# A change to a kernel

A Trainium2 kernel in Tile for eight cores. Each change is traced through the code before it is run; then its result is given, and at the end why.

## The reference

~~~python
import math
import jax, jax.numpy as jnp
from jax import lax
import numpy as np
D_MODEL = 1024
BATCH = 1
SEQ = 2048
DEPTH = 1
CHUNK = 64
MIX_WIDTH = D_MODEL
ATTN_WIDTH = MIX_WIDTH // 2
SGU_WIDTH = MIX_WIDTH - ATTN_WIDTH
HEAD_DIM = 64
N_HEADS = ATTN_WIDTH // HEAD_DIM
KV_HEADS = 2
GQA_GROUP = N_HEADS // KV_HEADS
WINDOW = 128
WINDOW_CHUNKS = WINDOW // CHUNK
ROPE_THETA = 10000.0
SGU_BLOCK = 128
SGU_GROUPS = 4
SGU_GROUP_DIM = SGU_WIDTH // SGU_GROUPS
Q_DIM = N_HEADS * HEAD_DIM
KV_DIM = KV_HEADS * HEAD_DIM
IN_DIM = Q_DIM + 2 * KV_DIM + 2 * SGU_WIDTH
D_FF = int(math.ceil((8 * D_MODEL / 3) / 256) * 256)
NORM_EPS = 1e-6
NEG_INF = -1e30
kernel_name = "hymba_swa_sink_gmlp_sandwich_block"
def rms_norm(x, g):
    xf = x.astype(jnp.float32)
    y = xf * lax.rsqrt(jnp.mean(xf * xf, axis=-1, keepdims=True) + NORM_EPS)
    return (y * g.astype(jnp.float32)).astype(x.dtype)
def layer_norm(x, g, b):
    xf = x.astype(jnp.float32)
    mu = jnp.mean(xf, axis=-1, keepdims=True)
    var = jnp.mean(jnp.square(xf - mu), axis=-1, keepdims=True)
    y = (xf - mu) * lax.rsqrt(var + NORM_EPS)
    return (y * g.astype(jnp.float32) + b.astype(jnp.float32)).astype(x.dtype)
def rope_tables(seq_len, dtype):
    inv_freq = 1.0 / (ROPE_THETA ** (jnp.arange(0, HEAD_DIM, 2, dtype=jnp.float32) / HEAD_DIM))
    pos = jnp.arange(seq_len, dtype=jnp.float32)
    ang = pos[:, None] * inv_freq[None, :]
    return jnp.cos(ang).astype(dtype), jnp.sin(ang).astype(dtype)
def apply_rope(t, cos, sin):
    t1, t2 = jnp.split(t, 2, axis=-1)
    c = cos[None, :, None, :]
    s = sin[None, :, None, :]
    return jnp.concatenate([t1 * c - t2 * s, t2 * c + t1 * s], axis=-1)
def chunk_window(t):
    parts = []
    for s in range(WINDOW_CHUNKS - 1, -1, -1):
        if s == 0:
            parts.append(t)
        else:
            shifted = jnp.pad(t, ((0, 0), (s, 0), (0, 0), (0, 0), (0, 0)))[:, :-s]
            parts.append(shifted)
    return jnp.concatenate(parts, axis=2)
def window_sink_attention(q, k, v, sinks):
    B, S = q.shape[0], q.shape[1]
    n_chunks = S // CHUNK
    W = WINDOW_CHUNKS * CHUNK
    qc = q.reshape(B, n_chunks, CHUNK, KV_HEADS, GQA_GROUP, HEAD_DIM)
    kw = chunk_window(k.reshape(B, n_chunks, CHUNK, KV_HEADS, HEAD_DIM))
    vw = chunk_window(v.reshape(B, n_chunks, CHUNK, KV_HEADS, HEAD_DIM))
    scale = 1.0 / math.sqrt(HEAD_DIM)
    scores = jnp.einsum('bnqkgd,bnjkd->bnkgqj', qc, kw).astype(jnp.float32) * scale
    key_chunk = jnp.arange(n_chunks)[:, None] - (WINDOW_CHUNKS - 1 - jnp.arange(W) // CHUNK)[None, :]
    valid = (key_chunk >= 0)[None, :, None, None, None, :]
    scores = jnp.where(valid, scores, NEG_INF)
    sink = jnp.broadcast_to(
        sinks.astype(jnp.float32).reshape(KV_HEADS, GQA_GROUP)[None, None, :, :, None, None],
        scores.shape[:-1] + (1,))
    probs = jax.nn.softmax(jnp.concatenate([scores, sink], axis=-1), axis=-1)[..., :-1]
    out = jnp.einsum('bnkgqj,bnjkd->bnqkgd', probs.astype(v.dtype), vw)
    return out.reshape(B, S, N_HEADS * HEAD_DIM)
def spatial_gating(u, v, ln_g, ln_b, w_s, b_s):
    B, S = u.shape[0], u.shape[1]
    n_blocks = S // SGU_BLOCK
    vn = layer_norm(v, ln_g, ln_b).reshape(B, n_blocks, SGU_BLOCK, SGU_GROUPS, SGU_GROUP_DIM)
    pos_chunk = jnp.arange(SGU_BLOCK) // CHUNK
    mask = (pos_chunk[:, None] >= pos_chunk[None, :]).astype(w_s.dtype)
    w_masked = w_s * mask[None]
    gate = jnp.einsum('gij,bnjgc->bnigc', w_masked, vn) + jnp.transpose(b_s)[None, None, :, :, None]
    return u * gate.reshape(B, S, SGU_WIDTH)
def swiglu(h, w_gate, w_up, w_down):
    return (jax.nn.silu(h @ w_gate) * (h @ w_up)) @ w_down
def setup_float32(seed: int = 0) -> dict:
    key = jax.random.key(0)
    ks = jax.random.split(key, 18)
    f32 = jnp.float32
    def gain(k, n):
        return 1.0 + 0.05 * jax.random.normal(k, (DEPTH, n), f32)
    return {
        "x": jax.random.normal(ks[0], (BATCH, SEQ, D_MODEL), f32),
        "norm_mix_pre": gain(ks[1], D_MODEL),
        "norm_mix_post": gain(ks[2], D_MODEL),
        "w_in": jax.random.normal(ks[3], (DEPTH, D_MODEL, IN_DIM), f32) * D_MODEL ** -0.5,
        "attn_sinks": 0.5 * jax.random.normal(ks[4], (DEPTH, N_HEADS), f32),
        "sgu_ln_g": gain(ks[5], SGU_WIDTH),
        "sgu_ln_b": 0.02 * jax.random.normal(ks[6], (DEPTH, SGU_WIDTH), f32),
        "sgu_w": jax.random.normal(ks[7], (DEPTH, SGU_GROUPS, SGU_BLOCK, SGU_BLOCK), f32) * SGU_BLOCK ** -0.5,
        "sgu_b": 1.0 + 0.1 * jax.random.normal(ks[8], (DEPTH, SGU_GROUPS, SGU_BLOCK), f32),
        "norm_out_attn": gain(ks[9], ATTN_WIDTH),
        "norm_out_sgu": gain(ks[10], SGU_WIDTH),
        "w_out": jax.random.normal(ks[11], (DEPTH, MIX_WIDTH, D_MODEL), f32) * MIX_WIDTH ** -0.5,
        "norm_ffn_pre": gain(ks[12], D_MODEL),
        "norm_ffn_post": gain(ks[13], D_MODEL),
        "w_gate": jax.random.normal(ks[14], (DEPTH, D_MODEL, D_FF), f32) * D_MODEL ** -0.5,
        "w_up": jax.random.normal(ks[15], (DEPTH, D_MODEL, D_FF), f32) * D_MODEL ** -0.5,
        "w_down": jax.random.normal(ks[16], (DEPTH, D_FF, D_MODEL), f32) * D_FF ** -0.5,
    }
def reference_float32(x, norm_mix_pre, norm_mix_post, w_in, attn_sinks, sgu_ln_g, sgu_ln_b,
              sgu_w, sgu_b, norm_out_attn, norm_out_sgu, w_out, norm_ffn_pre,
              norm_ffn_post, w_gate, w_up, w_down):
    B, S, _ = x.shape
    cos, sin = rope_tables(S, x.dtype)
    for l in range(DEPTH):
        h = rms_norm(x, norm_mix_pre[l])
        z = h @ w_in[l]
        o1 = Q_DIM
        o2 = o1 + KV_DIM
        o3 = o2 + KV_DIM
        o4 = o3 + SGU_WIDTH
        q = apply_rope(z[..., :o1].reshape(B, S, N_HEADS, HEAD_DIM), cos, sin)
        k = apply_rope(z[..., o1:o2].reshape(B, S, KV_HEADS, HEAD_DIM), cos, sin)
        v = z[..., o2:o3].reshape(B, S, KV_HEADS, HEAD_DIM)
        a_out = window_sink_attention(q, k, v, attn_sinks[l])
        g_in = jax.nn.gelu(z[..., o3:], approximate=False)
        s_out = spatial_gating(g_in[..., :SGU_WIDTH], g_in[..., SGU_WIDTH:],
                               sgu_ln_g[l], sgu_ln_b[l], sgu_w[l], sgu_b[l])
        mix = jnp.concatenate([rms_norm(a_out, norm_out_attn[l]),
                               rms_norm(s_out, norm_out_sgu[l])], axis=-1) @ w_out[l]
        x = x + rms_norm(mix, norm_mix_post[l])
        f = swiglu(rms_norm(x, norm_ffn_pre[l]), w_gate[l], w_up[l], w_down[l])
        x = x + rms_norm(f, norm_ffn_post[l])
    return x
_drawn_inputs = setup_float32
def setup_float32(seed=0):
    import zlib
    import numpy as np
    out = dict(_drawn_inputs(seed))
    spreads = {}
    factors = {'attn_sinks': 8.0, 'sgu_ln_g': 3.015, 'sgu_ln_b': 7.019}
    for name, (base, spread) in spreads.items():
        noise = np.random.default_rng([zlib.crc32(name.encode()), seed]).standard_normal(out[name].shape)
        drawn = base * np.exp(spread * noise) if base else spread * noise
        out[name] = __import__('jax').numpy.asarray(drawn.astype(out[name].dtype))
    for name, factor in factors.items():
        out[name] = (out[name] * factor).astype(out[name].dtype)
    return out
def setup_inputs():
    return {k: jnp.asarray(v).astype(jnp.bfloat16) for k, v in setup_float32(0).items()}
def reference(**inputs):
    out = reference_float32(**{k: v.astype(jnp.float32) for k, v in inputs.items()})
    return jax.tree.map(lambda v: v.astype(jnp.bfloat16), out)
~~~

## The kernel

This version passes the check below.

~~~python
import contextlib
import ml_dtypes
import numpy as np
import concourse.bass as bass
import concourse.tile as tile
from concourse import mybir
from concourse.masks import make_identity
from concourse.libnrt import (
    PhysicalAddress,
    get_dma_mask_from_physical,
    logical_to_physical_core_id,
)
BF = mybir.dt.bfloat16
F32 = mybir.dt.float32
AF = mybir.ActivationFunctionType
ALU = mybir.AluOpType
AX = mybir.AxisListType
D = 1024
FF = 2816
NFF = FF // 128
EPS = 1e-6
POOL = mybir.EngineType.Pool
SP = mybir.EngineType.SP
def input_shard_spec():
    return {"x": (None, ("core_a", "core_b", "hbm"), None)}
def _tables():
    pos = np.arange(2048).astype(np.float32)
    inv = (1.0 / (np.float32(10000.0) ** (np.arange(0, 64, 2, dtype=np.float32) / np.float32(64)))).astype(np.float32)
    ang = pos[:, None] * inv[None, :]
    c, s = np.cos(ang), np.sin(ang)
    mask = np.zeros((2048, 1), np.float32)
    mask[0:128] = -1e30
    return np.concatenate([c, -s, s, mask], axis=1).astype(ml_dtypes.bfloat16)
def kernel(tc, ins, outs):
    nc = tc.nc
    out = outs[0]
    x = ins["x"][0]
    def kview(name):
        return ins[name][0].rearrange("(k p) n -> p k n", p=128)
    w_in, w_out, w_gate, w_up, w_down = map(kview, ("w_in", "w_out", "w_gate", "w_up", "w_down"))
    tbl = nc.inline_tensor(_tables(), name="ropetbl")
    indt = nc.inline_tensor(np.kron(np.eye(4), np.ones((1, 128))).astype(ml_dtypes.bfloat16), name="indtbl")
    with contextlib.ExitStack() as es_:
        cp = es_.enter_context(tc.sbuf_pool(name="const", bufs=1))
        wp = es_.enter_context(tc.sbuf_pool(name="wring", bufs=10))
        ap_ = es_.enter_context(tc.sbuf_pool(name="acts", bufs=2))
        sm = es_.enter_context(tc.sbuf_pool(name="small", bufs=2))
        mmp = es_.enter_context(tc.psum_pool(name="mm", bufs=6))
        tpp = es_.enter_context(tc.psum_pool(name="tp", bufs=2))
        def mm():
            return mmp.tile([128, 512], F32, name="mm", tag="mm")
        at = mm
        def tp():
            return tpp.tile([128, 8, 128], BF, name="tp", tag="tp")
        es_.enter_context(tc.manual_schedule(engines={mybir.EngineType.PE, mybir.EngineType.Activation, POOL, mybir.EngineType.DVE}))
        ident = cp.tile([128, 128], BF, name="ident")
        gpre = cp.tile([8, 128], BF, name="gpre")
        nc.scalar.dma_start(gpre[:], ins["norm_mix_pre"][0].rearrange("(r c) -> r c", c=128))
        make_identity(nc, ident[:])
        prow = cp.tile([24, 128], BF, name="prow")
        for (nm, lo, n) in (("norm_ffn_pre", 0, 8), ("norm_out_attn", 8, 4), ("norm_out_sgu", 12, 4),
                            ("norm_ffn_post", 16, 8)):
            nc.gpsimd.dma_start(prow[lo:lo + n, :], ins[nm][0].rearrange("(r c) -> r c", c=128))
        sinkb = cp.tile([128, 8], BF, name="sinkb")
        nc.gpsimd.dma_start(sinkb[:], ins["attn_sinks"][0:1, :].to_broadcast([128, 8]))
        wq2 = [wp.tile([128, 4096], BF, name="w", tag="w") for _ in range(2)]
        wq4 = [w[:, 0:3072].rearrange("p (k n) -> p k n", n=768) for w in wq2]
        wqkv = [wq4[k // 4][:, k % 4, :] for k in range(8)]
        def qload(eng, k0, k1):
            eng.dma_start(wq4[k0 // 4][:, k0 % 4:k0 % 4 + k1 - k0, :], w_in[:, k0:k1, 0:768])
        xt = [ap_.tile([128, D], BF, name=f"x{t}", tag=f"x{t}", bufs=1) for t in range(2)]
        nc.sync.dma_start(xt[0][:], x[128:256, :])
        qload(nc.sync, 0, 1)
        qload(nc.sync, 1, 2)
        qload(nc.sync, 2, 4)
        nc.sync.dma_start(xt[1][:], x[0:128, :])
        qload(nc.sync, 4, 6)
        qload(nc.sync, 6, 8)
        pid = nc.sync.partition_id()
        cs2 = cp.tile([128, 2, 97], BF, name="cs2")
        nc.sync.dma_start(cs2[:], tbl[bass.ds(pid * 256, 256), :].rearrange("(t p) c -> p t c", p=128))
        cs = [cs2[:, 1, :], cs2[:, 0, :]]
        def wload(src, k0, k1, c0, c1, step=8):
            w = wp.tile([128, 4096], BF, name="w", tag="w")
            n = c1 - c0
            v = w[:, 0:(k1 - k0) * n].rearrange("p (k n) -> p k n", n=n)
            for k in range(k0, k1, step):
                e = min(k1, k + step)
                nc.sync.dma_start(v[:, k - k0:e - k0, :], src[:, k:e, c0:c1])
            return v
        def bload(name, n):
            t_ = cp.tile([128, n], BF, name=name + "_b")
            nc.sync.dma_start(t_[:], ins[name][0:1, :].to_broadcast([128, n]))
            return t_
        wv = wload(w_in, 0, 8, 1280, 1792, 4)
        sw = cp.tile([128, 4, 128], BF, name="sw")
        nc.sync.dma_start(sw[:], ins["sgu_w"][0].rearrange("g i j -> i g j"))
        wu = wload(w_in, 0, 8, 768, 1280, 2)
        lng = bload("sgu_ln_g", 512)
        bl = cp.tile([36, 128], BF, name="bl")
        br = cp.tile([36, 512], BF, name="br")
        ind = cp.tile([4, 512], BF, name="ind")
        lnb4 = cp.tile([4, 512], BF, name="lnb4")
        nc.gpsimd.memset(bl[:], 0.0)
        nc.gpsimd.memset(br[:], 0.0)
        nc.gpsimd.dma_start(bl[0:4, :], ins["sgu_b"][0])
        nc.gpsimd.dma_start(br[0:4, :], indt[:, :])
        nc.gpsimd.dma_start(ind[:], indt[:, :])
        nc.gpsimd.dma_start(lnb4[:], ins["sgu_ln_b"][0:1, :].to_broadcast([4, 512]))
        wo = [wload(w_out, 0, 4, 0, 1024, 1)]
        gpm = bload("norm_mix_post", D)
        wo.append(wload(w_out, 4, 8, 0, 1024, 1))
        mhalf = cp.tile([128, 1], F32, name="mhalf")
        nc.vector.memset(mhalf[:], -0.5)
        epst = cp.tile([128, 1], F32, name="epst")
        nc.vector.memset(epst[:], EPS)
        dummy = cp.tile([128, 1], F32, name="dummy")
        nc.scalar.activation(dummy[:], mhalf[:], AF.Exp)
        wz = cp.tile([128, 512], BF, name="wz")
        nc.vector.memset(wz[:], 0.0)
        def keep_warm(n):
            pz = mm()
            for i in range(n):
                nc.tensor.matmul(pz[:], wz[:, 0:128], wz[:], start=True, stop=True)
        keep_warm(5)
        ones64 = cp.tile([128, 64], BF, name="ones64")
        nc.gpsimd.memset(ones64[:], 1.0)
        def rstd_from(a, b=None, np_=128, keep=None):
            r = sm.tile([128, 1], F32, name="rstd", tag="rstd", bufs=12)
            ms = sm.tile([128, 1], F32, name="ms", tag="ms", bufs=8) if keep is None else keep
            nc.gpsimd.tensor_scalar(ms[0:np_], a, EPS, 1.0, ALU.add, ALU.mult)
            if b is not None:
                nc.gpsimd.tensor_scalar(ms[0:np_], b, ms[0:np_], 1.0, ALU.add, ALU.mult)
            nc.gpsimd.tensor_tensor(r[0:np_], ms[0:np_], mhalf[0:np_], ALU.pow)
            return r
        def meansq(in_, n, np_=128, total=None):
            junk = sm.tile([128, D], BF, name="junk", tag="junk", bufs=1)
            s = sm.tile([128, 1], F32, name="ssq", tag="ssq", bufs=8)
            nc.scalar.activation(junk[0:np_, 0:n], in_, AF.Square, scale=float((total or n) ** -0.5), accum_out=s[0:np_])
            return s
        xT = cp.tile([128, 8, 256], BF, name="xT")
        rs = [None, None]
        xms = [cp.tile([128, 1], F32, name=f"xms{t}") for t in range(2)]
        def xnorm(src, n, idx):
            rs[idx] = rstd_from(meansq(src[:], D, n)[0:n], None, n, xms[idx])
        def xT_scalar(p, off, ks):
            for k in ks:
                nc.scalar.activation(xT[:, k, off:off + 128], p[:, k, :], AF.Copy, scale=gx[:, k:k + 1])
        def xT_vector(p, off, n, a, b):
            nc.vector.tensor_tensor(xT[:, a:b, off:off + n], p[:, a:b, 0:n],
                                    gx[:, a:b].unsqueeze(2).to_broadcast([128, b - a, n]), ALU.mult)
        def xtrans(p, src, n, ks):
            for k in ks:
                nc.tensor.transpose(p[:, k, 0:n], src[0:n, k * 128:(k + 1) * 128], ident[0:n, 0:n])
        pq, pkv = [mm(), None], [mm(), mm()]
        def proj_q(t, k):
            nc.tensor.matmul(pq[t][:], xT[:, k, 128 * t:128 * t + 128], wqkv[k][:, 0:512], start=k == 0, stop=k == 7)
        def proj_kv(t, k):
            nc.tensor.matmul(pkv[t][:, 0:256], xT[:, k, 128 * t:128 * t + 128], wqkv[k][:, 512:768], start=k == 0, stop=k == 7)
        def qkv(t, ks):
            for k in ks:
                proj_kv(t, k)
                proj_q(t, k)
        def kv_b(ks):
            for k in ks:
                proj_kv(1, k)
        def q_b(ks):
            if pq[1] is None:
                pq[1] = mm()
            for k in ks:
                proj_q(1, k)
        kT = cp.tile([128, 320], BF, name="kT")
        hk = ap_.tile([128, 128], BF, name="hk", bufs=1)
        Vw = [cp.tile([128, 2, 65], BF, name=f"Vw{i}", tag=f"Vw{i}") for i in range(4)]
        qT = [None, None]
        mixT = [ap_.tile([128, 8, 128], BF, name="mixT") for _ in range(2)]
        hT = cp.tile([128, 8, 256], BF, name="hT")
        hff = cp.tile([128, NFF, 256], BF, name="hff")
        x2 = [None, None]
        rn = {}
        def rope(src, c, n, nh, m1, m2, eng=nc.vector, part=3):
            cosb = c[0:n, 0:32].unsqueeze(1).to_broadcast([n, 2 * nh, 32])
            nsin = c[0:n, 32:64].unsqueeze(1).to_broadcast([n, nh, 32])
            psin = c[0:n, 64:96].unsqueeze(1).to_broadcast([n, nh, 32])
            s4 = src.rearrange("p (h a d) -> p h a d", a=2, d=32)
            m4 = m2.rearrange("p (h a d) -> p h a d", a=2, d=32)
            if part & 1:
                eng.tensor_tensor(m4[:, :, 0, :], s4[:, :, 1, :], nsin, ALU.mult)
                eng.tensor_tensor(m4[:, :, 1, :], s4[:, :, 0, :], psin, ALU.mult)
            if part & 2:
                eng.tensor_tensor(m1.rearrange("p (h d) -> p h d", d=32), src.rearrange("p (h d) -> p h d", d=32), cosb, ALU.mult)
        def keys_b():
            hn = ap_.tile([128, 128], BF, name="hn", bufs=1)
            nc.scalar.activation(hn[:], pkv[1][:, 0:128], AF.Copy, scale=rs[1][:])
            hm1 = ap_.tile([128, 128], BF, name="hm1", tag="hm1", bufs=3)
            hm2 = ap_.tile([128, 128], BF, name="hm2", tag="hm2", bufs=3)
            rope(hn[:], cs[1], 128, 2, hm1[:], hm2[:], nc.gpsimd)
            nc.gpsimd.tensor_tensor(hk[:], hm1[:], hm2[:], ALU.add)
        def attn_chain(t):
            u = 1 - t
            nh = 10 if t == 0 else 8
            w = 64 * nh
            if t == 0:
                ka = ap_.tile([128, 128], BF, name="ka", bufs=1)
                hm1 = ap_.tile([128, 128], BF, name="hm1", tag="hm1", bufs=3)
                hm2 = ap_.tile([128, 128], BF, name="hm2", tag="hm2", bufs=3)
                rope(pkv[0][:, 0:128], csr[0], 128, 2, hm1[:], hm2[:])
                nc.vector.tensor_tensor(ka[:], hm1[:], hm2[:], ALU.add)
                keys_b()
                for i, kv in ((3, pkv[0]), (1, pkv[1])):
                    nc.scalar.activation(Vw[i][:, :, 0:64], kv[:, 128:256].rearrange("p (g d) -> p g d", d=64),
                                         AF.Copy, scale=rs[0 if i == 3 else 1][:])
            yield "evac"
            m1 = ap_.tile([128, 512], BF, name="m1", bufs=1)
            m2 = ap_.tile([128, 512], BF, name="m2", bufs=1)
            rope(pq[t][:], csr[t], 128, 8, m1[:], m2[:], part=1)
            yield "rope0"
            rope(pq[t][:], csr[t], 128, 8, m1[:], m2[:], part=2)
            yield "rope1"
            qr = ap_.tile([128, 4, 2, 64], BF, name="qr", bufs=1)
            nc.vector.tensor_tensor(qr[:].rearrange("p j g d -> p g j d"),
                                    m1[:].rearrange("p (g j d) -> p g j d", g=2, d=64),
                                    m2[:].rearrange("p (g j d) -> p g j d", g=2, d=64), ALU.add)
            if t == 0:
                nc.gpsimd.tensor_copy(Vw[2][64:128, :, 0:64], Vw[3][0:64, :, 0:64])
                nc.gpsimd.tensor_copy(Vw[2][0:64, :, 0:64], Vw[1][64:128, :, 0:64])
                nc.gpsimd.tensor_copy(Vw[0][64:128, :, 0:64], Vw[1][0:64, :, 0:64])
            yield "rope"
            if t == 0:
                ph = tp()
                nc.tensor.transpose(ph[:, 0, :], hk[:], ident[:])
                nc.tensor.transpose(ph[:, 1, :], ka[:], ident[:])
                nc.vector.tensor_copy(kT[:, 64:320], ph[:, 0:2, :].rearrange("p a b -> p (a b)"))
                yield "kT"
            p = tp()
            for j in range(4):
                nc.tensor.transpose(p[:, j, :], qr[:, j].rearrange("p g d -> p (g d)"), ident[:])
            yield "tq"
            q_ = ap_.tile([128, 4, 128], BF, name="qT")
            if t == 0:
                nc.vector.tensor_copy(q_[:], p[:, 0:4, :])
            else:
                nc.scalar.activation(q_[:], p[:, 0:4, :], AF.Copy)
            yield "qT"
            es = sm.tile([128, 8], F32, name="es")
            pss, nbs = [], []
            for g in range(2):
                ps = at()[:].rearrange("p (j k) -> p j k", j=4)
                for j in range(4):
                    for c in range(2):
                        nc.tensor.matmul(ps[64 * c:64 * c + 64, j, :],
                                         q_[64 * g:64 * g + 64, j, 64 * c:64 * c + 64],
                                         kT[64 * g:64 * g + 64, 128 * u + 64 * c:128 * u + 64 * c + 128],
                                         start=True, stop=True)
                pss.append(ps)
                yield f"score{g}"
            for g in range(2):
                mx = sm.tile([128, 4], F32, name="mx", bufs=4)
                nc.vector.tensor_reduce(mx[:], pss[g], AX.X, ALU.max)
                yield f"mx{g}"
                nb = sm.tile([128, 4], F32, name="nb", bufs=4)
                nc.vector.scalar_tensor_tensor(nb[:], mx[:], -0.125, nsink[:, 4 * g:4 * g + 4], ALU.mult, ALU.min)
                nc.gpsimd.tensor_tensor(es[:, 4 * g:4 * g + 4], nb[:], nsink[:, 4 * g:4 * g + 4], ALU.subtract)
                nbs.append(nb)
                yield f"max{g}"
            ptp = [tp(), tp()] if t else [tp()] * 2
            pT, pbs = [], []
            for g in range(2):
                pb = ap_.tile([128, 4, 128], BF, name="pb")
                for j in range(4):
                    nc.scalar.activation(pb[:, j, :], pss[g][:, j, :], AF.Exp, scale=0.125, bias=nbs[g][:, j:j + 1])
                if g == 1:
                    nc.scalar.activation(es[:], es[:], AF.Exp)
                pbs.append(pb)
                yield f"exp{g}"
            for g in range(2):
                for j in range(4):
                    nc.tensor.transpose(ptp[g][:, 4 * g + j, :], pbs[g][:, j, :], ident[:])
                yield f"tr{g}"
                pt_ = ap_.tile([128, 4, 128], BF, name="pT")
                nc.vector.tensor_copy(pt_[:], ptp[g][:, 4 * g:4 * g + 4, :])
                pT.append(pt_)
                yield f"pt{g}"
            a = ap_.tile([128, 512], BF, name="a", tag="a", bufs=4)
            pas = []
            for g in range(2):
                pa = at()[:, 0:260].rearrange("p (j d) -> p j d", d=65)
                for j in range(4):
                    for c in range(2):
                        nc.tensor.matmul(pa[64 * c:64 * c + 64, j, :], pT[g][:, j, 64 * c:64 * c + 64],
                                         Vw[2 * u + c][:, g, :], start=True, stop=True)
                pas.append(pa)
                yield f"pv{g}"
            def a_trans():
                p = tp()
                for k in range(4):
                    nc.tensor.transpose(p[:, k, :], a[:, 128 * k:128 * k + 128], ident[:])
                nc.vector.tensor_tensor(mixT[t][:, 0:4, :], p[:, 0:4, :], gfull[:, 8:12, :], ALU.mult)
                yield "aT"
            dens = [sm.tile([128, 4], F32, name="den", bufs=4) for _ in range(2)]
            for g in range(2):
                nc.vector.tensor_tensor(dens[g][:].unsqueeze(2), pas[g][:, :, 64:65], es[:, 4 * g:4 * g + 4].unsqueeze(2), ALU.add)
            for g in range(2):
                nc.vector.reciprocal(dens[g][:], dens[g][:])
            yield "den"
            for g in range(2):
                nc.vector.tensor_tensor(a[:, 256 * g:256 * g + 256].rearrange("p (j d) -> p j d", d=64), pas[g][:, :, 0:64],
                                        dens[g][:].unsqueeze(2).to_broadcast([128, 4, 64]), ALU.mult)
            yield "aw"
            if t == 0:
                yield from a_trans()
                rn["a"] = rstd_from(meansq(a[:], 512)[:])
                yield "anorm"
                return
            else:
                s_ = sm.tile([128, 1], F32, name="ssq", tag="ssq", bufs=8)
                nc.vector.scalar_tensor_tensor(junk2[:, 0:512], a[:], 1.0 / 512, a[:], ALU.mult, ALU.mult, accum_out=s_[:])
            r = rstd_from(s_[:])
            yield "anorm"
            nc.vector.tensor_scalar(a[:], a[:], r[:], None, ALU.mult)
            yield "asc"
            yield from a_trans()
        def sgu_chain(t):
            def proj(p, w, ks):
                for k in ks:
                    nc.tensor.matmul(p[:], xT[:, k, 128 * t:128 * t + 128], w[:, k, :], start=k == 0, stop=k == 7)
            pv = mm()
            for i in range(4):
                if t == 0 and i == 0:
                    proj(pv, wv, range(1))
                    yield "v"
                proj(pv, wv, range(1 if t == 0 and i == 0 else 2 * i, 2 * i + 2))
                yield f"v{i}"
            gv = ap_.tile([128, 512], BF, name="gv", tag="gv")
            def vgelu():
                nc.scalar.activation(gv[:], pv[:], AF.Gelu, scale=rs[t][:])
            def gstats():
                st = sm.tile([128, 6], F32, name="bst")
                nc.vector.bn_stats(st[:], gv[:])
                yield "bn"
                mv = sm.tile([128, 2], F32, name="mv")
                nc.vector.bn_aggr(mv[:], st[:])
                norm.extend([mv, rstd_from(mv[:, 1:2])])
                yield "gst"
            norm = []
            pu = mm()
            for i in range(4):
                proj(pu, wu, range(2 * i, 2 * i + 2))
                yield f"u{i}"
                if (t, i) in ((0, 1), (1, 3)):
                    vgelu()
                    yield "gv"
                    yield from gstats()
            gu = ap_.tile([128, 512], BF, name="gu", tag="a", bufs=4)
            nc.scalar.activation(gu[:], pu[:], AF.Gelu, scale=rs[t][:])
            yield "gu"
            mv, r = norm
            nc.vector.scalar_tensor_tensor(gv[:], gv[:], mv[:, 0:1], lng[:], ALU.subtract, ALU.mult)
            yield "ln"
            pg = at()
            nc.tensor.matmul(pg[:], bl[:], br[:], start=True, stop=False)
            yield "gb"
            swr = ap_.tile([128, 4, 128], BF, name="swr")
            nc.vector.tensor_scalar(swr[:], swT[:], r[:], None, ALU.mult)
            yield "lw"
            for g in range(4):
                nc.tensor.matmul(pg[:, 128 * g:128 * g + 128], swr[:, g, :], gv[:, 128 * g:128 * g + 128], start=False, stop=g == 3)
            yield "gate"
            s = ap_.tile([128, 512], BF, name="s")
            nc.vector.tensor_tensor(s[:], pg[:], gu[:], ALU.mult)
            yield "smul"
            def s_trans():
                p = tp()
                for k in range(4):
                    nc.tensor.transpose(p[:, k, :], s[:, 128 * k:128 * k + 128], ident[:])
                nc.vector.tensor_tensor(mixT[t][:, 4:8, :], p[:, 0:4, :], gfull[:, 12:16, :], ALU.mult)
                yield "sT"
            if t == 0:
                rn["s"] = rstd_from(meansq(s[:], 512)[:])
                yield "snorm"
                yield from s_trans()
                return
            r = rstd_from(meansq(s[:], 512)[:])
            yield "snorm"
            nc.vector.tensor_scalar(s[:], s[:], r[:], None, ALU.mult)
            yield "ssc"
            yield from s_trans()
        def post_stats(pm, n, gain):
            y = ap_.tile([128, 512], BF, name="y", bufs=3)
            nc.vector.tensor_tensor(y[:], pm[:], gain[:, 512 * n:512 * n + 512], ALU.mult)
            return meansq(pm[:], 512, total=D), y
        def post_apply(y, r, res, dst, n):
            sl = slice(512 * n, 512 * n + 512)
            nc.vector.scalar_tensor_tensor(dst[:, sl], y[:], r[:], res[:, sl], ALU.mult, ALU.add)
        def out_chain(t):
            pm = [mm(), mm()]
            def half(n, k0, k1, grp=8):
                for k in range(k0, k1):
                    nc.tensor.matmul(pm[n][:], mixT[t][:, k, :], wo[k // 4][:, k % 4, 512 * n:512 * n + 512],
                                     start=k % grp == 0, stop=k % grp == grp - 1)
            ss, ys, qs, crs = [], [], [], []
            def cross(n):
                cr = sm.tile([128, 1], F32, name="cr", bufs=4)
                nc.vector.scalar_tensor_tensor(junk2[:, 0:512], ys[n][:], 2.0 / D, xt[t][:, 512 * n:512 * n + 512],
                                               ALU.mult, ALU.mult, accum_out=cr[:])
                crs.append(cr)
            def stats(n):
                y = ap_.tile([128, 512], BF, name="y", bufs=3)
                nc.vector.tensor_tensor(y[:], pm[n][:], gpm[:, 512 * n:512 * n + 512], ALU.mult)
                ys.append(y)
                ss.append(meansq(pm[n][:], 512, total=D))
                if n:
                    cross(0)
                qs.append(meansq(y[:], 512, total=D))
            if t == 0:
                half(0, 0, 2, 4)
                yield "o00"
                half(0, 2, 4, 4)
                yield "o0x"
                ua_ = ap_.tile([128, D], F32, name="x2")
                def evac(n):
                    e = ua_[:, 512 * n:512 * n + 512]
                    nc.scalar.activation(e, pm[n][:], AF.Copy, scale=rn["a"][:])
                    return e
                ua = [evac(0)]
                yield "e0"
                half(1, 0, 2, 4)
                yield "o10"
                half(1, 2, 4, 4)
                yield "o12"
                ua.append(evac(1))
                yield "e1"
                pm = [mm(), mm()]
                def join(n):
                    u_ = ap_.tile([128, 512], BF, name="uj", tag=f"m{n + 1}", bufs=1)
                    nc.vector.scalar_tensor_tensor(u_[:], pm[n][:], rn["s"][:], ua[n], ALU.mult, ALU.add)
                    y = ap_.tile([128, 512], BF, name="y", bufs=3)
                    nc.vector.tensor_tensor(y[:], u_[:], gpm[:, 512 * n:512 * n + 512], ALU.mult)
                    ys.append(y)
                    ss.append(meansq(u_[:], 512, total=D))
                half(0, 4, 8, 4)
                join(0)
                qs.append(meansq(ys[0][:], 512, total=D))
                yield "o01"
                half(1, 4, 8, 4)
                yield "o11"
                join(1)
                cross(0)
                qs.append(meansq(ys[1][:], 512, total=D))
            else:
                half(0, 0, 4)
                yield "o00"
                half(1, 0, 4)
                yield "o10"
                half(0, 4, 8)
                s0, y = post_stats(pm[0], 0, gpm)
                ys.append(y)
                ss.append(s0)
                qs.append(meansq(y[:], 512, total=D))
                yield "o01"
                half(1, 4, 8)
                yield "o11"
                s0, y = post_stats(pm[1], 1, gpm)
                ys.append(y)
                ss.append(s0)
                cross(0)
                qs.append(meansq(y[:], 512, total=D))
            msy = sm.tile([128, 1], F32, name="msy")
            r = rstd_from(ss[0][:], ss[1][:], keep=msy)
            cross(1)
            yield "c1"
            qs = list(zip(qs, crs))
            ts = [sm.tile([128, 1], F32, name="xsum", bufs=4) for _ in range(2)]
            rr = sm.tile([128, 1], F32, name="rr")
            nc.vector.tensor_tensor(ts[1][:], qs[0][0][:], qs[1][0][:], ALU.add)
            nc.vector.reciprocal(rr[:], msy[:])
            nc.vector.tensor_tensor(ts[0][:], qs[0][1][:], qs[1][1][:], ALU.add)
            nc.vector.tensor_scalar(ts[1][:], ts[1][:], rr[:], xms[t][:], ALU.mult, ALU.add)
            yield "xs0"
            nc.vector.tensor_scalar(ts[0][:], ts[0][:], r[:], ts[1][:], ALU.mult, ALU.add)
            nc.vector.tensor_scalar(ts[1][:], ts[0][:], EPS, None, ALU.max)
            r2 = sm.tile([128, 1], F32, name="rstd", tag="rstd", bufs=12)
            nc.gpsimd.tensor_tensor(r2[:], ts[1][:], mhalf[:], ALU.pow)
            yield "xs"
            xx = ap_.tile([128, D], F32, name="x2")
            x2[t] = xx
            def resid():
                for n in range(2):
                    post_apply(ys[n], r, xt[t], xx, n)
                    yield f"x2{n}"
            if t == 1:
                yield from resid()
                h = ap_.tile([128, D], BF, name="h", tag="h")
                nc.scalar.activation(h[:, 704:1024], xx[:, 704:1024], AF.Copy, scale=r2[:])
                for (a_, b_) in ((0, 512), (512, 704)):
                    nc.vector.tensor_scalar(h[:, a_:b_], xx[:, a_:b_], r2[:], None, ALU.mult)
                yield "hs"
                for n in range(2):
                    p = tp()
                    for k in range(4 * n, 4 * n + 4):
                        nc.tensor.transpose(p[:, k, :], h[:, 128 * k:128 * k + 128], ident[:])
                    nc.vector.tensor_tensor(hT[:, 4 * n:4 * n + 4, 128 * t:128 * t + 128], p[:, 4 * n:4 * n + 4, :],
                                            gfull[:, 4 * n:4 * n + 4, :], ALU.mult)
                    yield f"h{n}"
            else:
                dg = [ap_.tile([128, 128], BF, name="dg", tag=f"dg{i}", bufs=1) for i in range(2)]
                nc.vector.tensor_scalar(dg[0][:], ident[:], r2[:], r[:], ALU.mult, ALU.mult)
                nc.vector.tensor_scalar(dg[1][:], ident[:], r2[:], None, ALU.mult)
                yield "hs"
                for n in range(2):
                    for k in (0, 2):
                        p = mm()[:, 0:256].rearrange("p (k t) -> p k t", k=2)
                        for i in range(2):
                            f0 = 128 * (k + i)
                            nc.tensor.matmul(p[:, i, :], ys[n][:, f0:f0 + 128], dg[0][:], start=True, stop=False)
                            nc.tensor.matmul(p[:, i, :], xt[t][:, 512 * n + f0:512 * n + f0 + 128], dg[1][:], start=False, stop=True)
                        nc.vector.tensor_tensor(hT[:, 4 * n + k:4 * n + k + 2, 0:128], p,
                                                gfull[:, 4 * n + k:4 * n + k + 2, :], ALU.mult)
                    yield f"h{n}"
                yield from resid()
        rx = cp.tile([128, 14336], BF, name="rx")
        rxs = [rx[:, 3584 * n:3584 * n + 3584].rearrange("p (r f) -> p r f", f=512) for n in range(2)]
        rh = [rx[:, 7168 + 1792 * i:7168 + 1792 * i + 1792].rearrange("p (r f) -> p r f", f=256) for i in range(4)]
        rxs += rh[0:2] + [rh[2 + h][64 * u:64 * u + 64] for h in range(2) for u in range(2)]
        halo = cp.tile([128, 192], BF, name="halo")
        cc = es_.enter_context(tc.collective(replica_groups=[list(range(8))], shared_outs=[rx[:], halo[:]], sems=10))
        def cores(arm):
            node = arm.logical - arm.logical % 8
            phys = [logical_to_physical_core_id(node % 128 + i, arm.node_id_4, trn_type="TRN2") for i in range(8)]
            return arm.logical % 8, phys
        def halo_send():
            vs = ap_.tile([64, 128], BF, name="vs", bufs=1)
            nc.gpsimd.tensor_copy(vs[:].rearrange("p (g d) -> p g d", d=64), Vw[3][64:128, :, 0:64])
            for arm in tc.SwitchCoreId([POOL], n=512):
                rank, phys = cores(arm)
                to = phys[(rank + 1) % 8]
                pa = PhysicalAddress.from_phys(to)
                for (dst, src, i) in ((halo[:, 0:64], kT[:, 256:320], 8), (halo[0:64, 64:192], vs[:], 9)):
                    cc.remote_dma(dst, src, remote_sem=cc.sems[i], pid=pa.pnc, routing_id=arm.pa.rid,
                                  dma_engine_mask=get_dma_mask_from_physical(arm.pa.phys, to))
        def halo_wait(i, part):
            for arm in tc.SwitchCoreId([POOL], n=512):
                rank, phys = cores(arm)
                mask = get_dma_mask_from_physical(phys[(rank - 1) % 8], phys[rank])
                cc.wait_inc(cc.sems[i], bin(mask).count("1"), acquire=[part])
        def halo_k():
            halo_wait(8, halo[:, 0:64])
            nc.gpsimd.tensor_scalar(kT[:, 0:64], halo[:, 0:64], mrest[:], None, ALU.mult)
            nc.gpsimd.tensor_tensor(kT[:, 0:64], kT[:, 0:64], kown[:], ALU.add)
        def halo_v():
            halo_wait(9, halo[0:64, 64:192])
            nc.gpsimd.tensor_scalar(Vw[0][0:64, :, 0:64], halo[0:64, 64:192].rearrange("p (g d) -> p g d", d=64),
                                    mrest[0:64], None, ALU.mult)
        pgt = mm()[:].bitcast(BF).rearrange("p (a b) -> p a b", b=128)
        nc.tensor.transpose(pgt[:, 0, 0:8], gpre[:], ident[0:8, 0:8])
        gx = cp.tile([128, 8], F32, name="gx")
        nc.vector.tensor_copy(gx[:], pgt[:, 0, 0:8])
        px = [tp(), tp()]
        xtrans(px[0], xt[0], 128, range(4))
        xtrans(px[1], xt[0], 128, range(4, 8))
        for a_ in (0, 2):
            xT_vector(px[0], 0, 128, a_, a_ + 2)
        xT_scalar(px[1], 0, range(4, 8))
        xnorm(xt[0], 128, 0)
        keep_warm(2)
        qkv(0, range(4))
        px = [tp(), tp()]
        xtrans(px[0], xt[1], 128, range(4))
        xtrans(px[1], xt[1], 128, range(4, 8))
        junk2 = sm.tile([128, D], BF, name="junk2", bufs=1)
        sqb = sm.tile([128, 1], F32, name="ssq", tag="ssq", bufs=8)
        nc.vector.scalar_tensor_tensor(junk2[:], xt[1][:], 1.0 / D, xt[1][:], ALU.mult, ALU.mult, accum_out=sqb[:])
        rs[1] = rstd_from(sqb[:], keep=xms[1])
        xT_vector(px[0], 128, 128, 0, 4)
        xT_scalar(px[1], 128, range(4, 8))
        csr = []
        def rope_scale(t):
            c = ap_.tile([128, 96], F32, name="csr", bufs=1, tag=f"csr{t}")
            nc.gpsimd.tensor_scalar(c[:], cs[t][:, 0:96], rs[t][:], 1.0, ALU.mult, ALU.mult)
            csr.append(c)
        rope_scale(0)
        qkv(0, range(4, 6))
        kv_b(range(6))
        for k in (6, 7):
            proj_kv(0, k)
        kv_b(range(6, 8))
        for k in (6, 7):
            proj_q(0, k)
        A, B = attn_chain(0), attn_chain(1)
        SA, SB = sgu_chain(0), sgu_chain(1)
        OA, OB = out_chain(0), out_chain(1)
        def go(ch, *names):
            for name in names:
                got = next(ch)
                assert got == name, (got, name)
        go(A, "evac")
        nsink = cp.tile([128, 8], F32, name="nsink")
        nc.gpsimd.tensor_scalar(nsink[:], sinkb[:], -1.0, None, ALU.mult)
        mcol = cp.tile([128, 1], F32, name="mcol")
        nc.gpsimd.tensor_copy(mcol[:], cs2[:, 0, 96:97])
        mfirst = cp.tile([128, 1], F32, name="mfirst")
        nc.gpsimd.tensor_scalar(mfirst[:], mcol[:], -1.0, None, ALU.is_lt)
        mrest = cp.tile([128, 1], F32, name="mrest")
        nc.gpsimd.tensor_scalar(mrest[:], mfirst[:], -1.0, 1.0, ALU.mult, ALU.add)
        rope_scale(1)
        for i in range(4):
            nc.gpsimd.memset(Vw[i][:, :, 64:65], 1.0)
        nc.gpsimd.tensor_copy(Vw[0][0:64, :, 64:65], mrest[0:64].unsqueeze(2).to_broadcast([64, 2, 1]))
        oh = cp.tile([128, 4, 36], BF, name="oh")
        nc.gpsimd.memset(oh[:], 0.0)
        for g in range(4):
            nc.gpsimd.memset(oh[:, g, 32 + g:33 + g], 1.0)
        swT = cp.tile([128, 4, 128], BF, name="swT")
        nc.gpsimd.memset(swT[64:128, :, 0:64], 0.0)
        go(A, "rope0", "rope1", "rope")
        q_b(range(6))
        go(A, "kT")
        q_b(range(6, 7))
        go(A, "tq", "qT")
        q_b(range(7, 8))
        go(SA, "v")
        pgt2 = mm()[:].bitcast(BF).rearrange("p (a b) -> p a b", b=128)
        nc.tensor.transpose(pgt2[:, 0, 0:24], prow[:], ident[0:24, 0:24])
        gcol = cp.tile([128, 24], BF, name="gcol")
        gfull = cp.tile([128, 16, 128], BF, name="gfull")
        def spread(a_):
            nc.gpsimd.tensor_copy(gfull[:, a_:a_ + 4, :], gcol[:, a_:a_ + 4].unsqueeze(2).to_broadcast([128, 4, 128]))
        halo_send()
        go(A, "score0", "score1", "mx0", "max0", "mx1", "max1")
        nc.vector.tensor_copy(gcol[:], pgt2[:, 0, 0:24])
        for a_ in (8, 12, 0, 4):
            spread(a_)
        go(A, "exp0", "exp1")
        swp = tp()
        for g in range(4):
            nc.tensor.transpose(swp[:, g, :], sw[:, g, :], ident[:])
        nc.vector.tensor_copy(swT[:, :, 64:128], swp[:, 0:4, 64:128])
        nc.vector.tensor_copy(swT[0:64, :, 0:64], swp[0:64, 0:4, 0:64])
        go(B, "evac", "rope0")
        go(SA, "v0", "v1", "v2", "v3")
        go(A, "tr0", "pt0")
        prs = mm()
        for g in range(4):
            nc.tensor.matmul(prs[0:36, 0:128], oh[:, g, :], swT[:, g, :], start=g == 0, stop=g == 3)
        go(SA, "u0")
        go(B, "rope1")
        go(A, "tr1", "pt1")
        nc.vector.tensor_copy(bl[32:36, :], prs[32:36, 0:128])
        go(B, "rope")
        go(SA, "u1", "gv")
        nc.gpsimd.tensor_tensor(br[32:36, :], lnb4[:], ind[:], ALU.mult)
        kown = ap_.tile([128, 64], BF, name="kown", bufs=1)
        nc.gpsimd.tensor_scalar(kown[:], kT[:, 64:128], mfirst[:], None, ALU.mult)
        go(A, "pv0", "pv1", "den", "aw")
        halo_k()
        go(SA, "bn", "gst", "u2")
        go(B, "tq", "qT")
        go(SA, "u3")
        go(A, "aT", "anorm")
        go(SA, "gu", "ln")
        nc.scalar.activation(dummy[:], mhalf[:], AF.Exp)
        halo_v()
        go(SA, "gb", "lw")
        go(B, "score0", "score1")
        go(OA, "o00")
        go(SA, "gate")
        go(OA, "o0x", "e0")
        go(B, "mx0")
        go(SA, "smul", "snorm")
        go(B, "max0")
        go(OA, "o10")
        go(SA, "sT")
        go(B, "mx1", "max1", "exp0")
        go(OA, "o12", "e1", "o01", "o11")
        go(OA, "c1")
        go(B, "exp1")
        go(SB, "v0", "v1", "v2", "v3", "u0", "u1", "u2", "u3")
        go(OA, "xs0", "xs")
        go(B, "tr0")
        nc.scalar.activation(dummy[:], mhalf[:], AF.Gelu)
        go(SB, "gv")
        go(OA, "hs")
        go(B, "pt0", "tr1", "pt1")
        go(OA, "h0", "h1")
        go(SB, "bn", "gst")
        go(B, "pv0", "pv1", "den", "aw")
        go(SB, "gu")
        nc.scalar.activation(dummy[:], mhalf[:], AF.Silu)
        flip = [0]
        def ffn(j, wg, wu_, jj, lo, hi):
            flip[0] += 1
            p = at() if flip[0] % 3 else mm()
            n = hi - lo
            pg, pu = p[:, 0:n], p[:, 256:256 + n]
            for (pp, w) in ((pg, wg), (pu, wu_)):
                for k in range(8):
                    nc.tensor.matmul(pp, w[:, k, 128 * jj:128 * jj + 128], hT[:, k, lo:hi], start=k == 0, stop=k == 7)
            s = ap_.tile([128, 256], BF, name="silu", bufs=3)
            nc.scalar.activation(s[:, 0:n], pg, AF.Silu)
            nc.vector.tensor_tensor(hff[:, j, lo:hi], pu, s[:, 0:n], ALU.mult)
        wd, wgu = [], []
        hook = {0: ((SB, "ln"),), 1: ((SB, "gb"), (SB, "lw"), (B, "anorm")), 2: ((SB, "gate"), (SB, "smul"), (SB, "snorm")), 3: ((B, "asc"),),
                4: ((OA, "x20"),), 5: ((B, "aT"), (SB, "ssc")), 6: ((SB, "sT"), (OB, "o00"), (OA, "x21")),
                7: ((OB, "o10"), (OB, "o01"), (OB, "o11"), (OB, "c1")), 8: ((OB, "xs0"), (OB, "xs")), 9: ((OB, "x20"),), 10: ((OB, "x21"),),
                11: ((OB, "hs"),), 13: ((OB, "h0"),), 14: ((OB, "h1"),)}
        for ch in range(6):
            c0, c1 = 512 * ch, min(FF, 512 * ch + 512)
            st = 2 if ch == 0 else 8
            wgu.append((wload(w_gate, 0, 8, c0, c1, st), wload(w_up, 0, 8, c0, c1, st)))
            if ch == 0:
                gpf = bload("norm_ffn_post", D)
            if ch == 3:
                for (lo, hi) in ((0, 128), (128, 256)):
                    for j in range(16):
                        ffn(j, *wgu[j // 4], j % 4, lo, hi)
                        if lo == 0:
                            for (chain, nm) in hook.get(j, ()):
                                go(chain, nm)
            elif ch > 3:
                for jj in range((c1 - c0) // 128):
                    ffn(4 * ch + jj, *wgu[ch], jj, 0, 256)
        for i in range(6):
            wd.append(wload(w_down, 4 * i, min(NFF, 4 * i + 4), 0, 1024))
        x2g = []
        for c in range(2):
            g_ = cp.tile([128, 512], F32, name=f"x2g{c}", tag=f"x2g{c}")
            nc.sync.dma_start(g_[:], x2[1][64 * c:64 * c + 64, :])
            x2g.append(g_)
        ova = out[0].rearrange("(r t p) (n f) -> t n p r f", t=2, p=128, n=2)
        ovb = out[0].rearrange("(r t c q) (n h f) -> t c h q n r f", t=2, c=2, q=64, n=2, h=2)
        ones4 = ones64[:, 0:4]
        gt = gcol[:, 16:24].rearrange("p (n i) -> p i n", n=2)
        if True:
            def ship(pieces):
                for arm in tc.SwitchCoreId([POOL, SP], n=512):
                    rank, phys = cores(arm)
                    for (i, src, store) in pieces:
                        sem = cc.sems[i]
                        if rank:
                            pa = PhysicalAddress.from_phys(phys[0])
                            cc.remote_dma(rxs[i][:, rank - 1, :], src, remote_sem=sem,
                                          pid=pa.pnc, routing_id=arm.pa.rid,
                                          dma_engine_mask=get_dma_mask_from_physical(arm.pa.phys, phys[0]))
                        else:
                            if i == 0:
                                cc.wait_entry_barrier(synchronizes=[rx[:]])
                            inc = sum(bin(get_dma_mask_from_physical(phys[q], phys[0])).count("1") for q in range(1, 8))
                            store(nc.gpsimd, 0, 1, src.unsqueeze(1))
                            cc.wait_inc(sem, inc, acquire=[rxs[i]])
                            store(nc.sync, 1, 8, rxs[i])
            def store_a(n):
                def st(eng, r0, r1, src):
                    eng.dma_start(ova[1, n][:, r0:r1, :], src)
                return st
            def store_b(c, h, p0, p1):
                def st(eng, r0, r1, src):
                    eng.dma_start(ovb[0, c, h].rearrange("q n r f -> (q n) r f")[p0:p1, r0:r1, :], src)
                return st
            nc.scalar.activation(dummy[:], epst[:], AF.Sqrt)
            sy = []
            for n in range(2):
                pd = mm()
                for j in range(NFF):
                    nc.tensor.matmul(pd[:], hff[:, j, 0:128], wd[j // 4][:, j % 4, 512 * n:512 * n + 512],
                                     start=j == 0, stop=j == NFF - 1)
                sy.append(post_stats(pd, n, gpf))
            ra = rstd_from(sy[0][0][:], sy[1][0][:])
            late = []
            for c in range(2):
                q0, q1 = 64 * c, 64 * c + 64
                pss, yt = mm(), tp()
                oc = ap_.tile([128, 512], BF, name="oc", tag="gv")
                def post(c, i, sq, y, pss, yt, oc):
                    for n in range(2):
                        nc.tensor.matmul(pss[:, 0:4], sq[:, n].rearrange("p t u -> p (t u)"), ones4,
                                         start=i == 0 and n == 0, stop=i == 3 and n == 1)
                    nc.tensor.transpose(yt[:, i, :], y[:].rearrange("p t n -> p (t n)"), ident[:])
                    if i < 3:
                        return
                    ms = sm.tile([128, 1], F32, name="ms", tag="ms", bufs=8)
                    nc.scalar.activation(ms[:], pss[:, 0:1], AF.Sqrt, bias=epst[:])
                    r = sm.tile([128, 1], F32, name="rstd", tag="rstd", bufs=12)
                    nc.vector.reciprocal(r[:], ms[:])
                    yf = yt[:].rearrange("p a b -> p (a b)")
                    for h in range(2):
                        sl = slice(256 * h, 256 * h + 256)
                        nc.vector.scalar_tensor_tensor(oc[:, sl], yf[:, sl], r[:], x2g[c][:, sl], ALU.mult, ALU.add)
                    cut = ((0, 128),) if c == 0 else ((0, 64), (64, 128))
                    ship([(2 + 2 * c + len(cut) * h + u, oc[p0:p1, 256 * h:256 * h + 256], store_b(c, h, p0, p1))
                          for h in range(2) for u, (p0, p1) in enumerate(cut)])
                for i in range(4):
                    last = c == 1 and i == 3
                    sq = ap_.tile([128, 2, 64, 2], BF, name="sq", tag="silu", bufs=3)
                    y = ap_.tile([128, 64, 2], BF, name="yT", tag="hm2", bufs=3)
                    for (d0, d1) in (((0, 1), (1, 2)) if last else ((0, 2),)):
                        nd = d1 - d0
                        pd = mm()[:, 0:64 * nd].rearrange("p (d t) -> p d t", d=nd)
                        for d in range(d0, d1):
                            for j in range(NFF):
                                m0 = 128 * i + 512 * d
                                nc.tensor.matmul(pd[:, d - d0, :], wd[j // 4][:, j % 4, m0:m0 + 128],
                                                 hff[:, j, 128 + q0:128 + q1], start=j == 0, stop=j == NFF - 1)
                        nc.scalar.activation(sq[:, d0:d1], pd.unsqueeze(3).to_broadcast([128, nd, 64, 2]), AF.Square, scale=1.0 / 32.0)
                        nc.vector.tensor_tensor(y[:, :, d0:d1].rearrange("p t n -> p n t"), pd,
                                                gt[:, i, d0:d1].unsqueeze(2).to_broadcast([128, nd, 64]), ALU.mult)
                    if c == 0 and i == 0:
                        o = ap_.tile([128, D], BF, name="o", tag="h")
                        for n in range(2):
                            post_apply(sy[n][1], ra, x2[0], o, n)
                        ship([(n, o[:, 512 * n:512 * n + 512], store_a(n)) for n in range(2)])
                    late.append((c, i, sq, y, pss, yt, oc))
                    while len(late) > (2 if c == 0 else 1):
                        post(*late.pop(0))
            post(*late.pop(0))
~~~

## The check

Each version is built for the chip and then run in the instruction-level simulator with its race detector on. The run must end, and the outputs must be finite and agree with the reference within bounds. A version can fail by a data race, a semaphore race, a deadlock, NaN or inf, wrong values, a read of memory that it has not written, or a refusal by the build. The simulator fills memory that was never written with NaN and refuses most reads of bytes that still belong to an earlier tile. Tile gives a tile its slot at its first write; tiles of one tag take their slots in the order in which the code first writes them, while other ready work may be reordered; a deadlock over slots is found when the kernel is built.

## Change 1, to the kernel above

~~~diff
--- before.py
+++ after.py
@@ -798,8 +798,8 @@
                         for d in range(d0, d1):
                             for j in range(NFF):
                                 m0 = 128 * i + 512 * d
-                                nc.tensor.matmul(pd[:, d - d0, :], wd[j // 4][:, j % 4, m0:m0 + 128],
-                                                 hff[:, j, 128 + q0:128 + q1], start=j == 0, stop=j == NFF - 1)
+                                nc.tensor.matmul(pd[:, d - d0, 0:64 - 16 * c * (j > 0)], wd[j // 4][:, j % 4, m0:m0 + 128],
+                                                 hff[:, j, 128 + q0:128 + q1 - 16 * c * (j > 0)], start=j == 0, stop=j == NFF - 1)
                         nc.scalar.activation(sq[:, d0:d1], pd.unsqueeze(3).to_broadcast([128, nd, 64, 2]), AF.Square, scale=1.0 / 32.0)
                         nc.vector.tensor_tensor(y[:, :, d0:d1].rearrange("p t n -> p n t"), pd,
                                                 gt[:, i, d0:d1].unsqueeze(2).to_broadcast([128, nd, 64]), ALU.mult)
~~~

### Trace

1. The diff has one hunk, in the last down-projection loop (second token tile). The matmul output changes from `pd[:, d - d0, :]` to `pd[:, d - d0, 0:64 - 16 * c * (j > 0)]`, and the moving operand from `hff[:, j, 128 + q0:128 + q1]` to `hff[:, j, 128 + q0:128 + q1 - 16 * c * (j > 0)]`. It touches the "mm" PSUM tag, `hff`, and no semaphore, pool tag or allocation.

2. Shapes by hand. For c = 0, `16 * 0 * (j > 0)` is 0 for each j, so the output is `0:64` and the moving operand `hff[:, j, 128:192]`, as before. For c = 1, q0 = 64 and q1 = 128. At j = 0, `(j > 0)` is False, the product is 0, the output is `0:64` and the moving operand is `hff[:, 0, 192:256]`, 64 columns. At j = 1, True counts as 1, so the output is `0:48` and the moving operand is `hff[:, 1, 192:240]`, 48 columns. At j = 21 it is again 48 and 48. The slice bounds are plain Python ints. Both sides agree in every trip, so no shape is refused.

3. Are all bytes of `pd` written before they are read? `pd = mm()[:, 0:64 * nd]`, viewed as `[128, nd, 64]`. For c = 1 the j = 0 matmul has `start=True` and writes all 64 columns of slice d, so columns 48 to 63 hold the j = 0 product. `Square` and the `tensor_tensor` into `y` read all 64 columns. No byte is unwritten, and no NaN arises from that read.

4. Do the accumulation bits cause trouble? By the Trainium skill's PSUM page a start clears the bits over the whole 2 KiB bank and sets those of the written columns. With d0, d1 = 0, 2 the d = 0 group runs all 22 matmuls, then the d = 1 group starts in the same bank. The clear leaves data of d = 0 intact, and that group is complete. Within a group, j = 1..21 find columns 0 to 47 set and add. Columns 48 to 63 are simply not addressed. The matmul with `stop` at j = 21 addresses only 48 columns; the same page measures the last flag as having no effect on hardware. Could the simulator refuse a read of columns that the matmul with `stop` did not address? No printed line shows such a rule, and the written bits are set for those columns by j = 0. That possibility stays small.

5. What values result? For c = 1 the tokens with n = 48..63 of the half, local columns 240 to 255 of `hff`, get only FF rows 0 to 127 of the contraction: 1 of 22 blocks. The full sum has 2816 terms. So for these 16 tokens the raw f in all 1024 features, i = 0..3 and d = 0, 1, is a partial sum of 128 terms.

6. Does the norm that follows hide this? `post` forms the mean square from `sq`, whose entries for these tokens come from the same partial sum, and `r` is its inverse root. The output is `yf * r + x2g`. The RMS norm rescales the partial vector to unit size, so its magnitude matches but its direction does not: the correlation with the full f is about sqrt(1/22), roughly 0.21. The difference between two unit-RMS vectors at that correlation has RMS about sqrt(2 - 0.43) = 1.25, against an output `x2 + f_norm` whose RMS is about 1.7. The error is of the order of the output itself for those tokens.

7. How many outputs carry it? The token order in `oc` pairs token and d on partitions via `y` as `[128, 64, 2]`; n = 48..63 gives partitions 96 to 127 for c = 1. Each core has 256 tokens, so 16 of 256, 6.25 percent of all rows, are wrong on every core. `store_b` ships them with piece u = 1 (`p0, p1` = 64, 128), so they reach `out`. An error of 1.25 on 6.25 percent of rows gives an overall relative error near 1.25 * 0.25 / 1.7 = 0.18. The bounds are not printed, but both the elementwise and aggregate error lie far above bf16 rounding.

8. Are order and waits altered? The readers `Square` and the multiply still depend on the same tile `pd`, all later matmuls write a subset of it, and Tile derives the dependence from those accesses. The matmuls run on one engine and, as the tensor-engine page states, complete in program order. The instruction count is unchanged, and so is the order in which the code first writes the "mm" tiles. No race or deadlock is added. Finite values follow: the mean square of a 128-term block is positive and `epst` is added.

9. Weighing. Build, slots and synchronisation hold; the deterministic fault is that columns 48 to 63 for c = 1 lack 21 of the 22 accumulation steps, on every schedule and core. The forecast is finite but wrong values, with a small remainder for a bound loose enough to let 6 percent of rows through, or for a group check by the tool.

Verdict before the run: it gives wrong values (chance of passing: 4 in 100).

### Result

The version gave wrong values.

~~~text
AssertionError: relative error 1.811231e-01 > 2e-2
assert 0.1811231415152678 < 0.02
~~~

## Why change 1 failed

Another version passed the same check. Against the failing version:

~~~diff
--- before.py
+++ after.py
@@ -765,6 +765,9 @@
                                      start=j == 0, stop=j == NFF - 1)
                 sy.append(post_stats(pd, n, gpf))
             ra = rstd_from(sy[0][0][:], sy[1][0][:])
+            seen = sm.tile([128, 2], F32, name="seen")
+            for c in range(2):
+                nc.vector.tensor_copy(seen[:, c:c + 1], x2g[c][:, 0:1])
             late = []
             for c in range(2):
                 q0, q1 = 64 * c, 64 * c + 64
@@ -798,8 +801,8 @@
                         for d in range(d0, d1):
                             for j in range(NFF):
                                 m0 = 128 * i + 512 * d
-                                nc.tensor.matmul(pd[:, d - d0, 0:64 - 16 * c * (j > 0)], wd[j // 4][:, j % 4, m0:m0 + 128],
-                                                 hff[:, j, 128 + q0:128 + q1 - 16 * c * (j > 0)], start=j == 0, stop=j == NFF - 1)
+                                nc.tensor.matmul(pd[:, d - d0, :], wd[j // 4][:, j % 4, m0:m0 + 128],
+                                                 hff[:, j, 128 + q0:128 + q1], start=j == 0, stop=j == NFF - 1)
                         nc.scalar.activation(sq[:, d0:d1], pd.unsqueeze(3).to_broadcast([128, nd, 64, 2]), AF.Square, scale=1.0 / 32.0)
                         nc.vector.tensor_tensor(y[:, :, d0:d1].rearrange("p t n -> p n t"), pd,
                                                 gt[:, i, d0:d1].unsqueeze(2).to_broadcast([128, nd, 64]), ALU.mult)
~~~

The message reports a relative error of 1.811231e-01 against a bound of 2e-2. The cause is `0:64 - 16 * c * (j > 0)` on the output, with the matching cut on `hff`. For c = 0 the term is 0. For c = 1 the j = 0 matmul writes 64 columns, and j = 1 to 21 write only columns 0 to 47. Columns 48 to 63 therefore keep the product of the first 128 of 2816 FF rows.

`Square` and the multiply into `y` read all 64 columns, so `post` normalises the partial vector to unit RMS. Its correlation with the full one is about sqrt(1/22) = 0.213, which makes the difference about sqrt(2 - 0.426) = 1.25. The output is a sum of three roughly unit-RMS terms, about 1.73. On 16 of a core's 256 tokens this gives 1.25 × 0.25 / 1.73 = 0.181, the printed figure.

The deciding rule is from code arithmetic: every column must receive all 22 contraction blocks. The second hunk restores `pd[:, d - d0, :]` and `hff[:, j, 128 + q0:128 + q1]`, which cures the sum. A chip would be harmed too: by the Trainium skill's PSUM page a matmul adds only at the elements it writes, so nothing supplies the missing products (not run).

The trace in hindsight. The forecast was right. Steps 2 and 5 decided it: 48 columns from j = 1 on, hence 1 of 22 blocks for columns 48 to 63. Steps 6 and 7 then predicted about 0.18, and the run printed 0.1811.

The recount agrees on local columns 240 to 255, partitions 96 to 127 after the transpose, 6.25 percent of rows, and 1.25 for the difference.

Step 4's doubt, whether the simulator refuses a read of columns that the matmul with `stop` did not address, is settled for this run: it reached the comparison. Step 7 had no printed bound to rest on; the message gives 2e-2. No second fault was named.

To carry over. When a change narrows a matmul's columns depending on the contraction index, count for each output column how many blocks reach it before its readers, since a full-width first matmul leaves finite partial sums that a following norm rescales to plausible size.
